# A change to a kernel

A Trainium2 kernel in Tile for eight cores. Each change is traced through the code before it is run; then its result is given, and at the end why.

## The inputs

From the reference program:

~~~python
D_MODEL = 1024
BATCH = 1
SEQ = 1024
DEPTH = 1
MEM_LEN = 256
POOL_WIDTH = 512
POOL_GROUPS = 4
POOL_GROUP_DIM = POOL_WIDTH // POOL_GROUPS
POOL_WINDOWS = (2, 4, 8, 16)
MEM_HEADS = 4
MEM_HEAD_DIM = 128
MEM_WIDTH = MEM_HEADS * MEM_HEAD_DIM
RWKV_HEAD_DIM = 64
RWKV_WIDTH = D_MODEL
RWKV_HEADS = RWKV_WIDTH // RWKV_HEAD_DIM
DECAY_LORA = 64
ICLR_LORA = 64
VRES_LORA = 32
GATE_LORA = 128
RWKV_COLS = 3 * RWKV_WIDTH + DECAY_LORA + ICLR_LORA + GATE_LORA
N_BRANCH = 3
OFF_Q = POOL_WIDTH
OFF_RWKV = OFF_Q + MEM_WIDTH
OFF_GATE = OFF_RWKV + RWKV_COLS
IN_COLS = OFF_GATE + N_BRANCH * D_MODEL
D_FF = 2816
CONV_WIDTH = 3
NORM_EPS = 1e-6
LNX_EPS = 64e-5
L2_EPS = 1e-12
kernel_name = "hybrid_pool_rwkv7_memxattn_convffn"
~~~

The reference program's inputs, by name, type and shape, before any split over the cores:

~~~text
x: bfloat16 [1, 1024, 1024]
mem: bfloat16 [1, 256, 1024]
mem_norm: bfloat16 [1024]
norm_mix_pre: bfloat16 [1, 1024]
norm_mix_post: bfloat16 [1, 1024]
w_in: bfloat16 [1, 1024, 7424]
mu_shift: bfloat16 [1, 3328]
pool_w: bfloat16 [1, 4, 128, 128]
pool_b: bfloat16 [1, 512]
pool_scale: bfloat16 [1, 512]
w_proj_pool: bfloat16 [1, 512, 1024]
w_mem_kv: bfloat16 [1, 1024, 1024]
w_proj_mem: bfloat16 [1, 512, 1024]
w0: bfloat16 [1, 1024]
w_up_decay: bfloat16 [1, 64, 1024]
a0: bfloat16 [1, 1024]
w_up_a: bfloat16 [1, 64, 1024]
w_up_g: bfloat16 [1, 128, 1024]
k_k: bfloat16 [1, 1024]
k_a: bfloat16 [1, 1024]
r_k: bfloat16 [1, 16, 64]
ln_x_w: bfloat16 [1, 1024]
ln_x_b: bfloat16 [1, 1024]
v0: bfloat16 [0, 1024]
w_down_v: bfloat16 [0, 1024, 32]
w_up_v: bfloat16 [0, 32, 1024]
w_proj_rwkv: bfloat16 [1, 1024, 1024]
gate_b: bfloat16 [1, 3, 1024]
w_o: bfloat16 [1, 1024, 1024]
norm_ffn_pre: bfloat16 [1, 1024]
norm_ffn_post: bfloat16 [1, 1024]
w_ffn_up: bfloat16 [1, 1024, 5632]
conv_w: bfloat16 [1, 3, 5632]
conv_b: bfloat16 [1, 5632]
w_ffn_down: bfloat16 [1, 2816, 1024]
~~~

## The kernel

This version passes the check below. Parts that the changes do not touch are left out, as marked.

~~~python
import concourse.bass as bass
import concourse.tile as tile
from concourse import mybir
from concourse.replica_groups import PhysicalAddress, get_dma_mask_from_physical, logical_to_physical_core_id
from concourse.kernels.custom_comms.mesh import tile_mesh_allgather_device, tile_mesh_alltoall_device
BF = mybir.dt.bfloat16
F32 = mybir.dt.float32
I32 = mybir.dt.int32
U8 = mybir.dt.uint8
AL = mybir.AluOpType
AF = mybir.ActivationFunctionType
AX = mybir.AxisListType
# ... lines 13 to 19 left out
ALL = [list(range(8))]
# ... lines 21 to 37 left out
def kernel(tc: tile.TileContext, ins: dict, outs: list) -> None:
    nc = tc.nc
    mm = nc.tensor.matmul
    V = nc.vector
    A = nc.scalar
    G = nc.gpsimd
    cst = tc.alloc_tile_pool(name="cst", bufs=1)
    mnp = tc.alloc_tile_pool(name="mnp", bufs=1)
    psp = tc.alloc_tile_pool(name="psp", bufs=1, space=bass.MemoryType.PSUM)
    OFFS = dict(hA=0, hB=9216, wr=18432, wl=30720, wq=49472, wp=57664, mem=65856, wkv=69952)
    o_ = 34816
    for n_, sz in (("kva", 4096), ("vm", 2048), ("pr", 2048), ("prT", 2048), ("qT", 1024), ("kvo", 512), ("mn", 2048)):
        OFFS[n_] = o_
        o_ += sz
    assert o_ <= 49472
    o_ = 72000
    for n_, sz in (("mT", 4096), ("hp", 2368), ("zp", 2368), ("ic", 2080), ("s2", 2368), ("s4", 1792), ("pool_t", 1056)):
        OFFS[n_] = o_
        o_ += sz
    assert o_ <= 88384, o_
    OFFS["s8"] = OFFS["mT"]
    OFFS["s16"] = OFFS["mT"] + 1216
    OFFS.update(wpr=49472, wo=33088, wpp=0, wpm=8192)
# ... lines 61 to 65 left out
    for n_, sz in (("AR", 4096), ("Arb", 2048), ("Ark", 2048), ("MT", 2048), ("RP", 2048),
                   ("vtok", 2048), ("btok", 2048), ("ktok", 2048), ("SS", 2176), ("Bt", 2048), ("ke", 2048), ("Kt", 2048), ("GT", 2048),
                   ("X0", 2048), ("XT0", 2048), ("TPa", 2048), ("TPb", 2048), ("Aak", 2048), ("wdec", 256), ("wgu", 256), ("WC", 64)):
        OFFS[n_] = nb
        nb += sz
    RE = nb
    OFFS.update({"zr0": SL[0], "zr1": SL[1], "zr2": SL[2], "zr3": SL[3], "zr4": SL[4], "lor": SL[5], "sgd": SL[6],
# ... lines 73 to 75 left out
                 "t1_0": FS[0], "t1_1": SL[7], "t1_2": OFFS["vtok"], "t1_3": OFFS["Arb"], "t1_4": FS[2]})
    o_ = (RE + 63) // 64 * 64
    TG = o_
    for n_, sz in (("tgs", 6272), ("tgr", 6272), ("m0", 2112)):
        OFFS[n_] = o_
        o_ += sz
    OFFS["lz"] = OFFS["tgr"] + 2304
    OFFS["yo"] = SL[0]
    UPO = [16384, 24576, 65856, 74048, OFFS["Bt"], OFFS["X0"]] + [RB + 8192 * i for i in range(5)]
    WDO = [RB + 40960 + 4096 * i for i in range(5)] + [49472 + 4096 * i for i in range(4)] + [16384, 20480]
    assert WDO[4] + 4096 <= OFFS["Bt"], (WDO[4], OFFS["Bt"])
    o_ = 0
    for n_, sz in (("mg", 2112), ("sqo", 2112), ("og", 2112), ("x1", 2112), ("x1g", 2112), ("h2", 2112)):
        OFFS[n_] = o_
        o_ += sz
    assert o_ <= 65856
    OFFS["ofl"] = OFFS["mg"]
    OFFS["ob"] = OFFS["og"]
    o_ = TG
    for n_, sz in (("act", 5632), ("c0", 3072), ("c1", 3072), ("d0", 1024)):
        OFFS[n_] = o_
        o_ += sz
    OFFS["d1"] = o_
    o_ += 1024
    def T(name, shape, dt, off=None, **kw):
        return mnp.tile(list(shape), dt, name=name, offset=OFFS[name] if off is None else off, **kw)
    nb_ = {"d": 0, "s": 0, "g": 0}
    def big(name, dt=F32):
        nb_["d"] ^= 1
        return psp.tile([128, 1024], dt, name=name, offset=4096 * nb_["d"])
    def one(name):
        nb_["s"] ^= 1
        return psp.tile([128, 512], F32, name=name, offset=2048 * (4 + nb_["s"]))
    def side(name, shape=(128, 512), dt=F32, tag=None):
        if tag is None:
            nb_["g"] ^= 1
            tag = "tg"[nb_["g"]]
        return psp.tile(list(shape), dt, name=name, offset=2048 * (6 if tag == "g" else 7))
# ... lines 114 to 137 left out
    for i, n in enumerate(["w0", "a0", "k_k", "k_a"]):
# ... lines 139 to 145 left out
    def wdma(out, in_, after=None):
# ... lines 147 to 193 left out
    def rstd1(ssum, name, n, eps):
        t = cst.tile([128, 1], F32, name=name)
        G.tensor_scalar(t[:], ssum, 1.0 / n, eps, AL.mult, AL.add)
# ... lines 197 to 200 left out
    def rows(i):
        return slice(64 * i, 64 * i + 64)
    def keepwarm(n, name):
        d_ = one(name)
# ... lines 205 to 216 left out
    A.activation(rsx[:, 8:9], ss[:, 8:9], AF.Abs_reciprocal_sqrt, scale=1.0 / 1024, bias=epst[:])
    keepwarm(7, "wu0")
    pG = side("pG", (128, 1024), BF)
# ... lines 220 to 239 left out
    dgx = T("dg8", [128, 128], BF, OFFS["tgr"])
# ... lines 241 to 244 left out
    with tc.collective(replica_groups=ALL, shared_outs=h8 + [lz[:]], sems=5) as cc:
        incs = []
        for kh in range(2):
            px = one(f"px8{kh}")
# ... lines 249 to 251 left out
            for j in range(2):
                ks = slice(4 * kh + 2 * j, 4 * kh + 2 * j + 2)
                V.tensor_tensor(hown[:, ks, :], px[:, 256 * j:256 * j + 256].rearrange("p (k c) -> p k c", k=2),
                                prg[:, ks].unsqueeze(2).to_broadcast([128, 2, 128]), AL.mult)
                incs.append(cc.remote_dma_broadcast_einops(h8[2 * kh + j], hown[:, ks, :].rearrange("p k c -> p (k c)"),
                                                           remote_sem=cc.sems[2 * kh + j], repeat="R p c -> S p R c"))
# ... lines 258 to 260 left out
        V.scalar_tensor_tensor(cblk[:], bones[:], -1.0 / 64, ident[:], AL.mult, AL.add)
# ... lines 262 to 287 left out
        plz = side("plz")
# ... lines 289 to 291 left out
        lzc = A.activation(lzo[:], plz[:, 0:256], AF.Copy)
        G.memset(msk65[:], 1.0)
        G.memset(msk65[:, :, 0:1], 0.0)
        incs.append(cc.remote_dma_broadcast_einops(lz[:], lzo[:], remote_sem=cc.sems[4], repeat="R p c -> S p R c"))
        for sem_, inc_, t_ in zip(cc.sems, incs, h8 + [lz[:]]):
            cc.wait_inc(sem_, inc_, acquire=[t_])
    TP += [idfill(f"TP{k}", OFFS["TPa" if k % 2 else "TPb"]) for k in range(1, 3)]
    for g in range(4):
        G.memset(ic[:, g, 17:130], 1.0 / (2 << g))
    for t_, o_ in ((2, OFF_R + 2048),):
        wdma(out=wr[t_][:], in_=w_in[:, bass.ds(pid_s * 128 + o_, 128)].rearrange("(k p) c -> p k c", p=128), after=lzc)
# ... lines 303 to 323 left out
    for t_, o_ in ((wq, OFF_Q), (wp, 0)):
        for i in range(2):
            wdma(out=t_[:, 4 * i:4 * i + 4], in_=w_in[512 * i:512 * i + 512, o_:o_ + 512].rearrange("(k p) c -> p k c", p=128))
# ... lines 327 to 331 left out
    pA = side("pA", (128, 1024), BF)
# ... lines 333 to 335 left out
    V.tensor_scalar(prd[:, 0:5], prm[:, 0:5], -1.0, 1.0, AL.mult, AL.add)
# ... lines 337 to 339 left out
    V.tensor_scalar(prd[:, 9:10], prm[:, 8:9], -0.5, 1.0, AL.mult, AL.add)
    mT = T("mT", [128, 8, 256], BF)
    dmt = [T(f"dm{t}", [128, 128], BF, OFFS["mn"] + 256 * t) for t in range(2)]
# ... lines 343 to 347 left out
    for g in range(4):
        V.tensor_scalar(ic[:, g, 0:17], tio[:, 0:17], pcol[:, 0:1], float(2 << g), AL.add, AL.min)
# ... lines 350 to 352 left out
    HS = [slice(0, 512), slice(512, 1024)]
# ... lines 354 to 361 left out
        o.e, o.name, o.dur, o.deps, o.fn, o.al, o.bonus, o.at, o.lag = e, name, dur, list(deps), fn, al, bonus, at, lag
# ... lines 363 to 389 left out
    op("A", "xTc", .95, ["pxo"], lambda: A.activation(xT[:, :, 2:130], PS["pxo"][:].rearrange("p (k c) -> p k c", k=8), AF.Copy), use=["pxo"])
# ... lines 391 to 405 left out
    for t in (2, 3, 4):
        for i in H2:
            def f(t=t, i=i):
                A.activation(L(T1[t][0], *f1k)[:, HS[i]], PS[f"z{t}{i}"][:], AF.Copy, scale=prd[:, PM[t]:PM[t] + 1])
            op("A", f"t1_{t}{i}", .54, [f"z{t}{i}_6"] + T1[t][1], f, use=[f"z{t}{i}"])
            def f(t=t, i=i):
# ... lines 412 to 414 left out
                V.scalar_tensor_tensor(z[:, o + 1:o + 512], PS[f"z{t}{i}"][:, 0:511], mu_, t1[:, o + 1:o + 512], AL.mult, AL.add)
                if i == 0:
                    V.tensor_copy(z[:, 0:1], t1[:, 0:1])
                else:
                    V.scalar_tensor_tensor(z[:, 512:513], PS[f"z{t}0"][:, 511:512], mu_, t1[:, 512:513], AL.mult, AL.add)
            op("V", f"mix{t}{i}", .70, [f"t1_{t}{i}"] + ([f"z{t}0_6"] if i else []), f, use=[f"z{t}{i}", f"z{t}0"])
    def lmix_ops(t, nm, t1n, zn, deps):
        for i in H2:
            def f(i=i):
                t1 = L(t1n, *f1k)
                A.activation(t1[:, HS[i]].rearrange("p (r c) -> p r c", r=4), lz[:, 4 * i:4 * i + 4, t * 128:t * 128 + 128], AF.Copy, scale=prd[:, t:t + 1])
            op("A", f"{nm}t{i}", .55, ["lz"] + deps, f)
            def f(i=i):
# ... lines 428 to 433 left out
                V.scalar_tensor_tensor(z3[:, r0:r1, 1:128], src[:, r0:r1, 0:127], prm[:, t:t + 1], t3[:, r0:r1, 1:128], AL.mult, AL.add)
                s0 = max(r0, 1)
                V.scalar_tensor_tensor(z3[:, s0:r1, 0:1], src[:, s0 - 1:r1 - 1, 127:128], prm[:, t:t + 1], t3[:, s0:r1, 0:1], AL.mult, AL.add)
# ... lines 437 to 440 left out
    for i in H2:
        sl = HS[i]
        def f(sl=sl):
# ... lines 444 to 447 left out
        op("A", f"tw{i}", .57, [f"pw{i}"], lambda i=i, sl=sl: A.activation(L("tw", *f1k)[:, sl], PS[f"pw{i}"][:], AF.Tanh, scale=0.5, bias=prd[:, 5:6]), use=[f"pw{i}"])
        op("G", f"sg{i}", .6, [f"tw{i}"], lambda i=i, sl=sl: G.tensor_scalar(sg65[:, 8 * i:8 * i + 8, 1:65], b8(TL["tw"][:, sl]), 0.5, 0.5, AL.mult, AL.add))
        def f(i=i):
            cum = L("cum", [128, 16, 65], F32)
            fl = lambda t_: t_[:, 8 * i:8 * i + 8].rearrange("p c t -> p (c t)")
            V.tensor_tensor_scan(fl(cum), fl(msk65), fl(sg65), 0.0, AL.mult, AL.add)
        op("V", f"scan{i}", 1.13, [f"sg{i}"], f)
        op("P", f"pa{i}", .22, [f"lorg{i}"], lambda i=i, sl=sl: mm(PS[f"pa{i}"][:], wdec[64:128, :], TL["lor"][64:128, sl], start=True, stop=True), al=F5(f"pa{i}"))
        op("A", f"ta{i}", .57, [f"pa{i}", "lm0", "lm1"], lambda i=i, sl=sl: A.activation(L("ta", *f1k)[:, sl], PS[f"pa{i}"][:], AF.Tanh, scale=0.5, bias=prd[:, 6:7]), use=[f"pa{i}"])
        op("G", f"na{i}", .52, [f"ta{i}"], lambda sl=sl: G.tensor_scalar(L("na", *bf1k)[:, sl], TL["ta"][:, sl], -0.5, -0.5, AL.mult, AL.add))
        op("A", f"sq{i}", .55, [f"mix2{i}"], lambda sl=sl: A.activation(L("sq", *bf1k)[:, sl], TL["zr2"][:, sl], AF.Square, scale=prd[:, 7:8]))
# ... lines 459 to 463 left out
    def f():
        x, y, t = nkt
        V.tensor_scalar(x[:], PS["pkk"][:, 0:16], 1e-12, None, AL.add)
        V.tensor_scalar(y[:].bitcast(I32), x[:].bitcast(I32), -0.5, float(0x5F3759DF), AL.mult, AL.add)
        for _ in range(2):
            V.tensor_tensor(t[:], y[:], y[:], AL.mult)
            V.scalar_tensor_tensor(t[:], t[:], -0.5, x[:], AL.mult, AL.mult)
            V.scalar_tensor_tensor(y[:], t[:], 1.5, y[:], AL.add, AL.mult)
        V.tensor_copy(L("nkb", [128, 16, 64], BF, OFFS["ke"])[:], y[:].unsqueeze(2).to_broadcast([128, 16, 64]))
# ... lines 473 to 477 left out
    for i in H2:
        sl, cs = HS[i], slice(8 * i, 8 * i + 8)
        op("P", f"pbk{i}", .25, ["nk"], lambda i=i: head_bcast(PS[f"pbk{i}"], TL["nkb"], 4 * i, 4), al=F5(f"pbk{i}"))
        op("A", f"W65{i}", .53, [f"scan{i}"], lambda cs=cs: A.activation(L("W65", [128, 16, 65], BF)[:, cs], TL["cum"][:, cs], AF.Exp, scale=-CDEC))
        op("A", f"Wi{i}", .53, [f"scan{i}"], lambda cs=cs: A.activation(L("Wi", [128, 16, 64], BF)[:, cs], TL["cum"][:, cs, 1:65], AF.Exp, scale=CDEC))
        op("G", f"AR1{i}", 1.04, [f"mix3{i}", f"W65{i}"], lambda sl=sl, cs=cs: G.tensor_tensor(L("AR", [128, 2, 16, 64], BF)[:, 1, cs], b8(TL["zr3"][:, sl]), TL["W65"][:, cs, 1:65], AL.mult))
        op("V", f"kk{i}", .66, [f"mix2{i}", f"pbk{i}"], lambda i=i, sl=sl: V.scalar_tensor_tensor(L("kk", *bf1k)[:, sl], TL["zr2"][:, sl], prd[:, 7:8], PS[f"pbk{i}"][:], AL.mult, AL.mult), use=[f"pbk{i}"])
        op("V", f"b1{i}", .34, [f"kk{i}", f"na{i}"], lambda sl=sl: V.tensor_tensor(L("b1", *bf1k)[:, sl], TL["kk"][:, sl], TL["na"][:, sl], AL.mult))
        op("V", f"AR0{i}", .34, [f"kk{i}", f"W65{i}"], lambda sl=sl, cs=cs: V.tensor_tensor(L("AR", [128, 2, 16, 64], BF)[:, 0, cs], b8(TL["kk"][:, sl]), TL["W65"][:, cs, 0:64], AL.mult))
        op("V", f"Bt{i}", .34, [f"b1{i}", f"Wi{i}"], lambda sl=sl, cs=cs: V.tensor_tensor(L("Bt", [128, 16, 64], BF)[:, cs], b8(TL["b1"][:, sl]), TL["Wi"][:, cs], AL.mult))
        op("V", f"fk{i}", .42, [f"ta{i}", "pkk"], lambda sl=sl: V.tensor_scalar(L("fk", *bf1k)[:, sl], TL["ta"][:, sl], prd[:, 8:9], prd[:, 9:10], AL.mult, AL.add))
        op("V", f"ke{i}", .34, [f"mix2{i}", f"fk{i}", "pbk0", "pbk1"], lambda sl=sl: V.tensor_tensor(L("ke", *bf1k)[:, sl], TL["zr2"][:, sl], TL["fk"][:, sl], AL.mult))
        op("V", f"Kt{i}", .34, [f"ke{i}", f"Wi{i}"], lambda sl=sl, cs=cs: V.tensor_tensor(L("Kt", [128, 16, 64], BF)[:, cs], b8(TL["ke"][:, sl]), TL["Wi"][:, cs], AL.mult))
        op("G", f"rkr{i}", 1.06, ["ke0", "ke1", f"mix3{i}"], lambda sl=sl: G.tensor_tensor(L("rkr", *bf1k)[:, sl], TL["zr3"][:, sl], TL["ke"][:, sl], AL.mult))
    def f():
        WC = TL["WC"] = T("WC", [128, 16], F32)
        A.activation(WC[:], TL["cum"][:, :, 64], AF.Exp, scale=-CDEC)
# ... lines 495 to 517 left out
    for b_ in range(3):
        for i in H2:
            key = f"gt{b_}{i}"
# ... lines 521 to 523 left out
            op("A", f"tgs{b_}{i}", .57, [f"{key}_3", "lp0"], lambda b_=b_, i=i, key=key: A.activation(
                tgs[:, 4 * i:4 * i + 4, b_, 2:130], PS[key][:].rearrange("p (r c) -> p r c", r=4), AF.Tanh, scale=0.5, bias=prd[:, 24 + b_:25 + b_]), use=[key])
            gall.append(f"tgs{b_}{i}")
    def f():
        G.tensor_copy(tgs[:, 1:8, :, 0:2], tgs[:, 0:7, :, 128:130])
        tgr = W["tgr"] = T("tgr", [128, 8, 3, 130], BF)
        tile_mesh_alltoall_device(tc, tgr[:].rearrange("p r b c -> p r (b c)"), tgs[:].rearrange("p r b c -> p r (b c)"), replica_groups=ALL)
# ... lines 531 to 533 left out
    for h in H2:
# ... lines 535 to 548 left out
        op("A", f"Arb{h}", .48, [f"gR{h}_1", "mix30", "mix31"], lambda h=h: A.activation(L("Arb", hq, BF)[:, h], q8(PS[f"gR{h}"][:]), AF.Copy), use=[f"gR{h}"])
# ... lines 550 to 557 left out
        op("V", f"Aak{h}", .6, [f"gK{h}0"], lambda h=h: V.tensor_tensor(L("Aak", hq, BF)[:, h], q8(PS[f"gK{h}0"][:]), bc8(mb_up), AL.mult), use=[f"gK{h}0"])
        op("A", f"Ark{h}", .48, [f"gK{h}1", "mix30", "mix31"], lambda h=h: A.activation(L("Ark", hq, BF)[:, h], q8(PS[f"gK{h}1"][:]), AF.Copy), use=[f"gK{h}1"])
# ... lines 560 to 566 left out
    for k in range(1, 6):
        mk = hu(mlev[k][:], k, 0).unsqueeze(1).to_broadcast([128, 8, 32 >> k, 1 << k])
        if k >= 3:
            def f(k=k):
                TP.append(idfill(f"TP{k}", OFFS["TPa" if k % 2 else "TPb"]))
            op("G", f"TP{k}", .98, [f"pxX{k - 2}{h}" for h in H2] + [f"pxT{k - 2}{h}" for h in H2] + ([f"TP{k - 1}"] if k > 3 else []), f)
        for h in H2:
# ... lines 574 to 581 left out
            if k < 5:
# ... lines 583 to 586 left out
                op("A", f"evX{k}{h}", .28, [f"pxX{k}{h}"], lambda k=k, h=h: A.activation(hc(X[:, h], k, 0), hc(q8(PS[f"pxX{k}{h}"][:]), k, 0), AF.Copy), use=[f"pxX{k}{h}"])
# ... lines 588 to 591 left out
            op("A", f"evXT{k}{h}", .28, [f"pxT{k}{h}"] + ([f"pxX{k}{h}"] if k < 5 else []), lambda k=k, h=h: A.activation(
                hc(XT[:, h], k, 1), hc(q8(PS[f"pxT{k}{h}"][:]), k, 1), AF.Copy), use=[f"pxT{k}{h}"])
# ... lines 594 to 601 left out
    op("A", "AZa", .96, ["psA"] + azd, lambda: [A.activation(L("AZ", *AZs)[:, h, :, 0, :], tv("psA")[:, :, h, :], AF.Copy) for h in H2], use=["psA"])
    op("P", "ptb", .5, ["Bt0", "Bt1"], lambda: tok_mm("ptb", TL["Bt"]), al=B1("ptb"))
    op("V", "btok", .6, ["ptb", "mix20", "mix21"], lambda: V.tensor_copy(L("btok", *tks)[:], tv("ptb")), use=["ptb"])
    op("P", "ptk", .5, ["Kt0", "Kt1"], lambda: tok_mm("ptk", TL["Kt"]), al=B1("ptk"))
    op("V", "ktok", .6, ["ptk"], lambda: V.tensor_copy(L("ktok", *tks)[:], tv("ptk")), use=["ptk"])
    for i in H2:
# ... lines 608 to 612 left out
        op("A", f"vtok{i}", .48, [f"pv{i}", "mix20", "mix21"], lambda i=i: A.activation(L("vtok", *tks)[:, 4 * i:4 * i + 4].rearrange("p q h v -> p (q h v)"), PS[f"pv{i}"][:], AF.Copy), use=[f"pv{i}"])
    for h in H2:
# ... lines 615 to 618 left out
        op("A", f"AZz{h}", .48, [f"pz{h}"] + azd, lambda h=h: A.activation(L("AZ", *AZs)[:, h, :, 1, :], q8(PS[f"pz{h}"][:]), AF.Copy), use=[f"pz{h}"])
# ... lines 620 to 622 left out
    for u in H2:
        qs = slice(4 * u, 4 * u + 4)
        for h in H2:
# ... lines 626 to 630 left out
            op("V", f"PQa{h}{u}", .34, [key, "sg0", "sg1"], lambda h=h, qs=qs, key=key: V.tensor_copy(L("PQ", *PQs)[:, h, qs, 0, :], q4(PS[key][:])[:, :, 0, :]), use=[key])
            op("A", f"PQz{h}{u}", .30, [key, "sg0", "sg1"], lambda h=h, qs=qs, key=key: A.activation(L("PQ", *PQs)[:, h, qs, 1, :], q4(PS[key][:])[:, :, 1, :], AF.Copy), use=[key])
        pqa, pqz = [f"PQa{h}{u}" for h in H2], [f"PQz{h}{u}" for h in H2]
        for p in H2:
# ... lines 635 to 644 left out
            op("A", "MT" + up, .31, ["pM" + up], lambda p=p, up=up, qs=qs, e4=e4: A.activation(L("MT", hq, BF)[:, p, qs, :], e4("pM" + up), AF.Copy), use=["pM" + up])
            def f(p=p, o4=o4, qr=qr, up=up):
                for h in H2:
                    for q in qr:
                        o_ = o4("pN" + up, h, q)
                        mm(o_, TL["btok"][rows(p), q, h, :], TL["PQ"][rows(p), h, q, 1, :], start=True, stop=False)
                        mm(o_, TL["ktok"][rows(p), q, h, :], TL["vtok"][rows(p), q, h, :], start=False, stop=True)
# ... lines 652 to 661 left out
            op("A", "RP" + up, .31, ["pR" + up], lambda p=p, up=up, qs=qs, e4=e4: A.activation(L("RP", hq, BF)[:, p, qs, :], e4("pR" + up), AF.Copy), use=["pR" + up])
            def f(p=p, o4=o4, qr=qr, up=up):
                for h in H2:
                    for q in qr:
                        o_ = o4("pY" + up, h, q)
                        mm(o_, TL["PQ"][rows(p), h, q, 1, :], TL["Arb"][rows(p), h, q, :], start=True, stop=False)
                        mm(o_, TL["vtok"][rows(p), q, h, :], TL["Ark"][rows(p), h, q, :], start=False, stop=True)
            op("P", "pY" + up, .35, pqz + ["ArbG0", "ArbG1", "ArkG0", "ArkG1", "vtok0", "vtok1"], f, al=F5("pY" + up))
            op("A", "Yb" + up, .31, ["pY" + up, "WC", "Wi0", "Wi1", "W650", "W651"], lambda p=p, up=up, qs=qs, e4=e4: A.activation(
                L("Yb", [128, 8, 2, 64], F32)[:, qs, p, :], e4("pY" + up), AF.Copy), use=["pY" + up])
    op("V", "S0", .1, ["NW00"], lambda: V.tensor_copy(L("SS", [128, 17, 64], BF)[:, 1, :], TL["NW"][:, 0, 0, :]))
    for c in range(1, 16):
        q, p = divmod(c, 2)
        u = c // 8
        if c < 15:
# ... lines 677 to 680 left out
            op("V", f"S{c}", .2, [f"pS{c}", f"NW{u}{p}"], lambda c=c, q=q, p=p: V.scalar_tensor_tensor(
                TL["SS"][:, c + 1, :], PS[f"pS{c}"][:, 0:64], TL["WC"][:, c:c + 1], TL["NW"][:, p, q, :], AL.mult, AL.add), use=[f"pS{c}"], bonus=4)
        def f(c=c, q=q, p=p, u=u):
            if c == 1:
                mm(PS["ya0"][:, 0:64], zer[:, 0:128], zer[:, 0:64], start=True, stop=True)
            for h in H2:
                o_ = PS[f"ya{u}"][rows(h), (c % 8) * 64:(c % 8 + 1) * 64]
                mm(o_, TL["SS"][rows(h), c, :], TL["RP"][rows(h), p, q, :], start=True, stop=False)
                mm(o_, TL["SS"][rows(h), c, :], TL["AR"][rows(h), 1, c, :], start=False, stop=True)
        op("P", f"ya_{c}", .14, [f"S{c - 1}", f"RP{u}{p}"] + ([f"ya_{c - 1}"] if c not in (1, 8) else []), f, al=F5(f"ya{u}") if c in (1, 8) else None, use=[f"ya{u}"])
    lmix_ops(1, "lg", "t1_1", "zr1", ["AR00", "AR01", "AR10", "AR11", "scan0", "scan1", "Bt0", "Bt1"])
    for i in H2:
        sl = HS[i]
        op("A", f"sgd{i}", .52, [f"lg{i}"], lambda sl=sl: A.activation(L("sgd", *bf1k)[:, sl], TL["zr1"][:, sl], AF.Tanh, scale=0.5))
        op("G", f"sgdG{i}", .52, [f"sgd{i}"], lambda sl=sl: G.tensor_scalar(TL["sgd"][:, sl], TL["sgd"][:, sl], 0.5, 0.5, AL.mult, AL.add))
        op("P", f"pgu{i}", .22, [f"sgdG{i}", "d_mem"], lambda i=i, sl=sl: mm(PS[f"pgu{i}"][:], wgu[:], TL["sgd"][:, sl], start=True, stop=True), al=F5(f"pgu{i}"))
        op("A", f"gg{i}", .48, [f"pgu{i}", "b10", "b11"], lambda i=i, sl=sl: A.activation(L("gg", *bf1k)[:, sl], PS[f"pgu{i}"][:], AF.Copy), use=[f"pgu{i}"])
        op("A", f"ggw{i}", .57, [f"pgu{i}", "lp0", "pw0", "pw1", "pa0", "pa1"], lambda i=i, sl=sl: A.activation(L("ggw", *bf1k)[:, sl], PS[f"pgu{i}"][:], AF.Copy, scale=prm[:, 10:11]), use=[f"pgu{i}"])
        op("P", f"pb{i}", .22, [f"rkr{i}", "lp1"], lambda i=i, sl=sl: mm(PS[f"pb{i}"][:], bonr[:], TL["rkr"][:, sl], start=True, stop=True), al=F5(f"pb{i}"))
        op("V", f"bon{i}", .6, [f"pb{i}", f"mix4{i}", "ke0", "ke1", "kk0", "kk1", "sq0", "sq1"], lambda i=i, sl=sl: V.tensor_tensor(L("bon", *bf1k)[:, sl], PS[f"pb{i}"][:], TL["zr4"][:, sl], AL.mult), use=[f"pb{i}"])
        for j in H2:
            s4_ = slice(512 * i + 256 * j, 512 * i + 256 * j + 256)
            op("V", f"bo2{i}{j}", .4, [f"bon{i}", f"gg{i}", "lp0"], lambda s4_=s4_: V.scalar_tensor_tensor(
                TL["bon"][:, s4_], TL["bon"][:, s4_], prm[:, 11:12], TL["gg"][:, s4_], AL.add, AL.mult))
# ... lines 705 to 714 left out
    for i in H2:
        sl = HS[i]
        def f(i=i, sl=sl):
            V.tensor_tensor(L("y", *bf1k)[:, sl], PS[f"ya{i}"][:], TL["Yb"][:, 4 * i:4 * i + 4].rearrange("p q a t -> p (q a t)"), AL.add)
# ... lines 719 to 728 left out
        op("V", f"yg{i}", .34, [f"y{i}", f"ggw{i}"] + pqall, lambda sl=sl: V.tensor_tensor(L("yg", *bf1k)[:, sl], TL["y"][:, sl], TL["ggw"][:, sl], AL.mult))
        op("P", f"pby{i}", .25, [f"ny{i}"], lambda i=i: head_bcast(PS[f"pby{i}"], TL[f"ny{i}b"], 0, 4), al=F5(f"pby{i}"))
        op("V", f"y1{i}", .6, [f"yg{i}", f"pby{i}"], lambda i=i, sl=sl: V.tensor_tensor(L("y1", *bf1k)[:, sl], TL["yg"][:, sl], PS[f"pby{i}"][:], AL.mult), use=[f"pby{i}"])
        op("V", f"yo{i}", .34, [f"y1{i}", f"bo2{i}0", f"bo2{i}1", "lor0", "lor1", "lorg0", "lorg1"], lambda i=i, sl=sl: V.tensor_tensor(
            yo_()[:, 4 * i:4 * i + 4, 2:130], TL["y1"][:, sl].rearrange("p (r c) -> p r c", r=4), TL["bon"][:, sl].rearrange("p (r c) -> p r c", r=4), AL.add))
    yrecv = cst.tile([128, 8, 130], BF, name="yrecv")
    def f():
        yo = TL["yo"]
        TL["yoc"] = G.tensor_copy(yo[:, 1:8, 0:2], yo[:, 0:7, 128:130])
        inc = ycc[1].remote_dma_broadcast_einops(yrecv[:], yo[:], remote_sem=ycc[1].sems[0], rearrange="R P S F -> S P R F")
        ycc[1].wait_inc(ycc[1].sems[0], inc, acquire=[yrecv[:]])
# ... lines 740 to 742 left out
    def f():
        ycc.append(tc.collective(replica_groups=ALL, shared_outs=[yrecv[:]], sems=1))
# ... lines 745 to 749 left out
    def f():
        G.tensor_scalar(rm[:], ss[:, 9:11], 1.0 / 1024, 1e-6, AL.mult, AL.add)
        G.tensor_tensor(rm[:], rm[:], halfneg[:].to_broadcast([128, 2]), AL.pow)
    op("G", "rm", .9, ["msq0", "msq1"], f)
    op("V", "dmt", .33, ["rm"], lambda: [V.tensor_scalar(dmt[t][:], ident[:], rm[:, t:t + 1], None, AL.mult) for t in H2])
    op("G", "wkvm", 1.9, ["d_wkv", "lp0"], lambda: G.tensor_tensor(wkv[:], wkv[:], prm[:, 20:28].unsqueeze(2).to_broadcast([128, 8, 128]), AL.mult))
    for t in H2:
        for kh in H2:
# ... lines 758 to 763 left out
            op("A", f"mT{t}{kh}", .48, [key], lambda t=t, kh=kh, key=key: A.activation(
                mT[:, 4 * kh:4 * kh + 4, t * 128:(t + 1) * 128], PS[key][:].rearrange("p (k c) -> p k c", k=4), AF.Copy), use=[key])
# ... lines 766 to 771 left out
    op("A", "kvo", .26, ["pkv"], lambda: A.activation(kvo[:], PS["pkv"][:, 0:256], AF.Copy), use=["pkv"])
    op("C", "kva", .3, ["kvo"], lambda: tile_mesh_allgather_device(tc, kva[:], kvo[:], "R p c -> S p R c", replica_groups=ALL), lag=4.5)
# ... lines 774 to 790 left out
    op("A", "qT", .48, ["q7"], lambda: A.activation(qT[:].rearrange("p a b -> p (a b)"), PS["pq_"][:], AF.Copy), use=["pq_"])
# ... lines 792 to 796 left out
    op("A", "vm", .9, ["pvm"], lambda: A.activation(vm[:].rearrange("p a b c -> p (a b c)"), PS["pvm"][:], AF.Copy), use=["pvm"])
    for g2 in H2:
# ... lines 799 to 807 left out
        def f(g2=g2, key=key):
            for i in H2:
                hh = 2 * g2 + i
                A.activation(pr[:, hh, :], PS[key][:, i * 256:(i + 1) * 256], AF.Exp, scale=sc, bias=mx[:, hh:hh + 1], accum_out=sme[:, hh:hh + 1])
# ... lines 812 to 822 left out
        op("A", f"prT{g2}", .48, [f"ppt{g2}"], lambda g2=g2: A.activation(
            prT[:, 4 * g2:4 * g2 + 4].rearrange("p a b -> p (a b)"), PS["ppt"][:, 512 * g2:512 * g2 + 512], AF.Copy), use=["ppt"])
# ... lines 825 to 829 left out
    op("A", "oT", .48, ["po1"], lambda: A.activation(oT[:, :, 2:130], PS["po"][:].rearrange("p (a b) -> p a b", a=4), AF.Copy), use=["po"])
    def f():
        G.tensor_copy(hx[:, 0:8].rearrange("p (a b) -> p a b", b=2), oT[:, :, 128:130])
        G.tensor_copy(hx[:, 8:24].rearrange("p (a b) -> p a b", b=2), xT[:, :, 128:130])
        tile_mesh_allgather_device(tc, hxr[:, 1:9, :], hx[:], "R p c -> S p R c", replica_groups=ALL)
# ... lines 835 to 848 left out
    for g2 in H2:
# ... lines 850 to 857 left out
        op("A", f"zp{g2}", .31, [f"{key}_3"], lambda g2=g2, key=key: A.activation(zp[:, 2 * g2:2 * g2 + 2, :], PS[key][:, 0:292].rearrange("p (a b) -> p a b", a=2), AF.Copy), use=[key])
    op("G", "s2", 1.36, ["zp0", "zp1"], lambda: G.tensor_tensor(s2[:, :, 1:146], zp[:, :, 1:146], zp[:, :, 0:145], AL.add))
    op("G", "s4", 1.04, ["s2"], lambda: G.tensor_tensor(s4[:, :, 3:146], s2[:, 1:4, 3:146], s2[:, 1:4, 1:144], AL.add))
    def f():
        s8 = L("s8", [128, 2, 146], F32)
        G.tensor_tensor(s8[:, :, 7:146], s4[:, 1:3, 7:146], s4[:, 1:3, 3:142], AL.add)
    op("G", "s8", .72, ["s4", "pkv"], f)
    def f():
        s8, s16 = TL["s8"], L("s16", [128, 1, 146], F32)
        G.tensor_tensor(s16[:, :, 15:146], s8[:, 1:2, 15:146], s8[:, 1:2, 7:138], AL.add)
# ... lines 868 to 872 left out
    for g2 in H2:
# ... lines 874 to 878 left out
        def f(g2=g2, key=key):
            for i in H2:
                g = 2 * g2 + i
                A.activation(mix[:, g, :], PS[key][:, i * 130:(i + 1) * 130], AF.Identity, scale=prm[:, 16 + g:17 + g], bias=prd[:, 12 + g:13 + g])
# ... lines 883 to 885 left out
    for n_, (c0, cn) in enumerate(CB):
        for br in H2:
# ... lines 888 to 895 left out
            def f(c0=c0, cn=cn, br=br, key=key):
                V.scalar_tensor_tensor(mtp[:, br, 0:cn, :], W["tgr"][:, c0:c0 + cn, 2 * br, :], 1.0, PS[key][:, 0:cn * 130].rearrange("p (a b) -> p a b", a=cn), AL.add, AL.mult)
            op("V", f"mtp{c0}{br}", .47, [f"{key}_{cn - 1}", "tgr"] + ([f"m0{CB[n_ - 1][0]}"] if n_ else []), f, use=[key])
        def f(c0=c0, cn=cn):
            m0 = W["m0"] = L("m0", [128, 8, 130], BF)
            V.tensor_tensor(m0[:, c0:c0 + cn, :], mtp[:, 0, 0:cn, :], mtp[:, 1, 0:cn, :], AL.add)
        op("V", f"m0{c0}", .28, [f"mtp{c0}0", f"mtp{c0}1"], f)
    gfpost = cst.tile([128, 1024], BF, name="gfpost")
# ... lines 904 to 912 left out
    def load_up(j, after=None):
        t = T(f"up{j}", [128, 8, 2, 256], BF, UPO[j])
        for gv in range(2):
            wdma(out=t[:, :, gv, :], in_=wup[:, gv * DFF + j * 256:gv * DFF + (j + 1) * 256].rearrange("(k p) c -> p k c", p=128), after=after)
        upw[j] = t
    def load_dn(j, after=None):
# ... lines 919 to 923 left out
    gmm = [f"gt{b_}{i}_3" for b_ in range(3) for i in H2]
    hused = zall + gmm + ["hp"]
    aA = [f"ArbG{h}" for h in H2] + [f"gK{h}{i}" for h in H2 for i in H2] + ["ptb", "ptk", "rkr0", "rkr1", "pt50", "pt51"]
    op("S", "gfpost", 0.8, zall, lambda: wdma(out=gfpost[:], in_=ins["norm_ffn_post"][0:1, :].to_broadcast([128, 1024])), bonus=50)
# ... lines 928 to 953 left out
    free = {"P": 16.0, "A": 18.2, "V": 21.8, "G": 19.2, "S": 30.0, "C": 0.0}
# ... lines 955 to 958 left out
    PRI = {"h0": 23.41, "h1": -17.9, "h2": -7.95, "h3": -34.78, "lz": 85.02, "d_r": 0.68, "d_v": -3.99, "d_g0": -50.88, "d_par": 31.12, "d_mem": -58.94, "d_g1": -55.88,
# ... lines 960 to 1005 left out
           "pyb60_1": -71.42, "mtp60": -43.31, "pyb61_0": -46.47, "pyb61_1": -49.84, "mtp61": -7.91, "m06": -38.46, "gfpost": 161.34, "up1": -79.73, "wpr": -23.26,
# ... lines 1007 to 1052 left out
            free[e] = end
        if e == "C":
            free["G"] = end
            free["C"] = end + o.lag
        for k in set(o.use):
            nuse[k] -= 1
            lastuse[k] = max(lastuse.get(k, 0.0), end)
            if nuse[k] == 0:
                bankfree[where[k]] = lastuse[k] + (.15 if e != "P" else 0.0)
        ready.remove(n)
        for s in succ[n]:
            ndep[s] -= 1
            if ndep[s] == 0:
                ready.append(s)
    assert len(done) == len(ORDER), [n for n in ORDER if n not in done]
    for it in plan:
        if it[0] == "kw":
            d_ = psp.tile([128, 512], F32, name=f"kw{it[3]}", offset=2048 * it[1])
            for _ in range(it[2]):
                mm(d_[:], zer[:, 0:128], zer[:], start=True, stop=True)
        elif it[0] == "alloc":
            key, shape, dt = it[1]
            PS[key] = psp.tile(list(shape), dt, name=key, offset=2048 * it[2])
        else:
            fn = OPS[it[1]].fn
            if fn:
                fn()
    yoc = TL["yoc"]
    free_run[0] = True
    for j in range(11):
        load_dn(j, yoc)
        if j + 3 >= 4 and j + 3 <= 10:
            load_up(j + 3, yoc)
    m0, wpr, wo = W["m0"], W["wpr"], W["wo"]
    fb = sorted(range(8), key=lambda b: bankfree[b])
    pO = [psp.tile([128, 512], F32, name=f"pO{i}", offset=2048 * fb[i]) for i in range(3)]
    def po_ap(c0, n=1):
        b = c0 // 3
        return pO[b][:, (c0 - 3 * b) * 130:(c0 - 3 * b + n) * 130]
    prmb = T("prmb", [128, 8, 130], BF, 84000)
    G.tensor_copy(prmb[:], prm[:, 36:44].unsqueeze(2).to_broadcast([128, 8, 130]))
    for c0, cn in CB:
        mm(po_ap(c0, cn), zer[:, 0:128], zer[:, 0:cn * 130], start=True, stop=False)
    mg = T("mg", [128, 8, 130], BF)
    for c0, cn in CB:
        p_ = psp.tile([128, 512], F32, name=f"pyr{c0}", offset=2048 * fb[3 + c0 // 3])
        for i in range(cn):
            for k in range(8):
                mm(p_[:, i * 130:(i + 1) * 130], wpr[:, k, (c0 + i) * 128:(c0 + i + 1) * 128], yrecv[:, k, :], start=(k == 0), stop=(k == 7))
        V.scalar_tensor_tensor(mg[:, c0:c0 + cn, :], W["tgr"][:, c0:c0 + cn, 1, :], 1.0, p_[:, 0:cn * 130].rearrange("p (a b) -> p a b", a=cn), AL.add, AL.mult)
        V.tensor_tensor(mg[:, c0:c0 + cn, :], mg[:, c0:c0 + cn, :], m0[:, c0:c0 + cn, :], AL.add)
    for c0, cn in CB:
        for ct in range(8):
            for k in range(c0, c0 + cn):
                mm(po_ap(ct), wo[:, k, ct * 128:(ct + 1) * 128], mg[:, k, :], start=False, stop=(k == 7 and ct in (2, 5, 7)))
    def chan_rsqrt(srcs, n, name):
        ps = one(name)
        for i, s_ in enumerate(srcs):
            mm(ps[:, 0:130], onesb[:], s_, start=(i == 0), stop=(i == len(srcs) - 1))
        rb = cst.tile([128, 130], BF, name=name + "b")
        A.activation(rb[:], ps[:, 0:130], AF.Abs_reciprocal_sqrt, scale=1.0 / n, bias=epst[:])
        return rb
    sqo = T("sqo", [128, 8, 130], BF)
    og = T("og", [128, 8, 130], BF)
    for c0, cn in CB:
        v3 = po_ap(c0, cn).rearrange("p (a b) -> p a b", a=cn)
        A.activation(sqo[:, c0:c0 + cn, :], v3, AF.Square)
        V.tensor_tensor(og[:, c0:c0 + cn, :], v3, prd[:, 16 + c0:16 + c0 + cn].unsqueeze(2).to_broadcast([128, cn, 130]), AL.mult)
    r1 = chan_rsqrt([sqo[:, i, :] for i in range(8)], 4096, "n1")
    keepwarm(4, "wu2")
    x1 = T("x1", [128, 8, 130], BF)
    x1g = T("x1g", [128, 8, 130], BF)
    KA, KB = slice(0, 6), slice(6, 8)
    def rb_(r, n):
        return r[:].unsqueeze(1).to_broadcast([128, n, 130])
    V.tensor_tensor(og[:, KA], og[:, KA], rb_(r1, 6), AL.mult)
    G.tensor_tensor(og[:, KB], og[:, KB], rb_(r1, 2), AL.mult)
    V.tensor_tensor(x1[:, KA], og[:, KA], xT[:, KA], AL.add)
    gx = G.tensor_tensor(x1[:, KB], og[:, KB], xT[:, KB], AL.add)
    A.activation(sqo[:, KA], x1[:, KA], AF.Square)
# ... lines 1133 to 1139 stand in the diff
        for gv in range(2):
            for k in ks:
                mm(p0[gv][:, i * 130:(i + 1) * 130], upw[0][:, k, gv, i * 128:(i + 1) * 128], x1g[:, k, :], start=(k == 0), stop=(k == 7))
    px1 = psp.tile([128, 1024], BF, name="px1", offset=4096)
    for k in range(8):
        nc.tensor.transpose(px1[:, k * 128:(k + 1) * 128], x1[:, k, 2:130], ident[:])
    up0(0, range(6))
    for k in range(8):
# ... lines 1148 to 1153 stand in the diff
    V.tensor_scalar(r2[:, 0:2], r2[:, 0:2], pcol[:, 1:2], None, AL.mult)
    h2 = T("h2", [128, 8, 130], BF)
    for sl in (slice(0, 3), slice(3, 8)):
        V.tensor_tensor(h2[:, sl], x1g[:, sl], rb_(r2, sl.stop - sl.start), AL.mult)
    s0 = [T(f"s0{gv}", [128, 2, 130], F32, OFFS[("sqo", "mg")[gv]]) for gv in range(2)]
    c_ = [T(f"c0{gv}", [128, 2, 128], F32, OFFS[f"c{gv}"]) for gv in range(2)]
    d_ = [T(f"d0{gv}", [128, 2, 128], BF, OFFS[f"d{gv}"]) for gv in range(2)]
    for gv in range(2):
        V.tensor_tensor(s0[gv][:], p0[gv][:, 0:260].rearrange("p (i t) -> p i t", i=2), rb_(r2, 2), AL.mult)
    for gv in range(2):
        for i in range(2):
            ct = gv * 22 + i
# ... lines 1166 to 1175 stand in the diff
        for half in range(2):
            sl = slice(half * 512, half * 512 + 512)
# ... lines 1178 to 1190 stand in the diff
                for k in range(8):
                    mm(pua[i][gv], upw[j][:, k, gv, i * 128:(i + 1) * 128], h2[:, k, :], start=(k == 0), stop=(k == 7))
        if j >= 3:
            down(j - 3)
        dp = d_
        c_ = [T(f"c{j}{gv}", [128, 2, 128], F32, OFFS[f"c{gv}"] + 1024 * (j % 3)) for gv in range(2)]
        d_ = [T(f"d{j}{gv}", [128, 2, 128], BF, OFFS[f"d{gv}"] + 512 * (j % 2)) for gv in range(2)]
        for i in range(2):
            for gv in range(2):
                ct, pu = gv * 22 + 2 * j + i, pua[i][gv]
                A.activation(c_[gv][:, i, :], pu[:, 2:130], AF.Identity, scale=cvw[:, 88 + ct:89 + ct], bias=prm[:, 44 + ct:45 + ct])
                V.scalar_tensor_tensor(c_[gv][:, i, :], pu[:, 1:129], cvw[:, 44 + ct:45 + ct], c_[gv][:, i, :], AL.mult, AL.add)
            for gv in range(2):
                ct, pu = gv * 22 + 2 * j + i, pua[i][gv]
                V.scalar_tensor_tensor(d_[gv][:, i, :], pu[:, 0:128], cvw[:, ct:ct + 1], c_[gv][:, i, :], AL.mult, AL.add)
            if j == 10:
                A.activation(d_[0][:, i], d_[0][:, i], AF.Gelu_apprx_tanh)
# ... lines 1208 to 1215 stand in the diff
    down(9)
    for i in range(2):
        for half in range(2):
            mm(pF[half][:], act[:, 20 + i, :], wdw[20 + i][:, HS[half]], start=False, stop=(i == 1))
    A.activation(warm[:, 1:2], d_[0][:, 0, 0:1], AF.Abs_reciprocal_sqrt)
    pgf = T("ofl", [128, 512], F32)
    ob = T("ob", [128, 1024], BF)
    for i in range(2):
        A.activation(junk[:, HS[i]], pF[i][:], AF.Square, accum_out=ss[:, 11 + i:12 + i])
    V.tensor_scalar(ss[:, 13:14], ss[:, 11:12], 1.0 / 1024, 1e-6, AL.mult, AL.add)
# ... lines 1226 to 1238 stand in the diff
        phys = [logical_to_physical_core_id(arm.logical - rank + r, arm.node_id_4, trn_type="TRN2") for r in range(8)]
# ... lines 1240 to 1252 stand in the diff
        p_.release()
~~~

## The check

Each version is built for the chip and then run in the instruction-level simulator with its race detector on. The run must end, and the outputs must be finite and agree with the reference within bounds. A version can fail by a data race, a semaphore race, a deadlock, NaN or inf, wrong values, a read of memory that it has not written, or a refusal by the build. The simulator fills memory that was never written with NaN and refuses most reads of bytes that still belong to an earlier tile. Tile gives a tile its slot at its first write; tiles of one tag take their slots in the order in which the code first writes them, while other ready work may be reordered; a deadlock over slots is found when the kernel is built.

## Change 1, to the kernel above

~~~diff
--- before.py
+++ after.py
@@ -1133,7 +1133,7 @@
     A.activation(sqo[:, KB], x1[:, KB], AF.Square)
     V.tensor_tensor(x1g[:, KA], x1[:, KA], prmb[:, KA], AL.mult)
     V.tensor_tensor(x1g[:, KB], x1[:, KB], prmb[:, KB], AL.mult)
-    p0 = [side("pu00", tag="g"), one("pu01")]
+    p0 = [psp.tile([128, 512], F32, name=f"pu0{gv}", offset=2048 * (6 - 2 * gv)) for gv in range(2)]
     n2 = psp.tile([128, 512], F32, name="n2", offset=2048 * 7)
     act = T("act", [128, 22, 128], BF)
     def up0(i, ks):
@@ -1148,6 +1148,8 @@
         mm(n2[:, 0:130], onesb[:], sqo[:, k, :], start=(k == 0), stop=(k == 7))
     up0(0, range(6, 8))
     up0(1, range(8))
+    xrow = T("xrow", [128, 1024], BF, 81920)
+    A.activation(xrow[:], px1[:], AF.Copy)
     r2 = cst.tile([128, 130], BF, name="n2b")
     A.activation(r2[:], n2[:, 0:130], AF.Abs_reciprocal_sqrt, scale=1.0 / 1024, bias=epst[:])
     table(AF.Gelu_apprx_tanh)
@@ -1166,10 +1168,10 @@
             A.activation(c_[gv][:, i, :], s0[gv][:, i, 2:130], AF.Identity, scale=cvw[:, 88 + ct:89 + ct], bias=prm[:, 44 + ct:45 + ct])
             V.scalar_tensor_tensor(c_[gv][:, i, :], s0[gv][:, i, 1:129], cvw[:, 44 + ct:45 + ct], c_[gv][:, i, :], AL.mult, AL.add)
             V.scalar_tensor_tensor(d_[gv][:, i, :], s0[gv][:, i, 0:128], cvw[:, ct:ct + 1], c_[gv][:, i, :], AL.mult, AL.add)
-    oall = [T(f"oall{i}", [128, 8, n], BF, 33088 + 4096 * i) for i, n in enumerate((256, 768))]
+    oall = [T(f"oall{i}", [128, 8, n], BF, 33088 + 4096 * i) for i, n in enumerate((256,) * 4)]
     for o_ in oall:
         G.memset(o_[:], 0.0)
-    oblk = tc.collective(replica_groups=ALL, shared_outs=[o_[:] for o_ in oall], sems=2)
+    oblk = tc.collective(replica_groups=ALL, shared_outs=[o_[:] for o_ in oall], sems=4)
     occ = oblk.__enter__()
     pF = [psp.tile([128, 512], F32, name=f"pF{i}", offset=2048 * i) for i in range(2)]
     def down(j):
@@ -1178,13 +1180,13 @@
             for i in range(2):
                 kk_ = 2 * j + i
                 mm(pF[half][:], act[:, kk_, :], wdw[kk_][:, sl], start=(kk_ == 0), stop=(kk_ == 21))
-    xrow = T("xrow", [128, 1024], BF, OFFS["x1g"])
     for j in range(1, 11):
+        bk = ((6, 4), (7, 5), (2, 3))
         if j == 10:
-            pus = [[psp.tile([128, 512], F32, name=f"pu10{gv}0", offset=2048 * (2 + gv)) for gv in range(2)], [side("pu1001", tag="g"), one("pu1011")]]
+            pus = [[psp.tile([128, 512], F32, name=f"pu10{gv}{i}", offset=2048 * bk[i + 1][gv]) for gv in range(2)] for i in range(2)]
             pua = [[pus[i][gv][:, 0:130] for gv in range(2)] for i in range(2)]
         else:
-            pus = [side(f"pu{j}0", tag="gt"[j % 2]), one(f"pu{j}1")]
+            pus = [psp.tile([128, 512], F32, name=f"pu{j}{gv}", offset=2048 * bk[j % 3][gv]) for gv in range(2)]
             pua = [[pus[gv][:, i * 130:(i + 1) * 130] for gv in range(2)] for i in range(2)]
         for i in range(2):
             for gv in range(2):
@@ -1208,8 +1210,6 @@
             if i == 0:
                 A.activation(dp[0][:], dp[0][:], AF.Gelu_apprx_tanh)
                 V.tensor_tensor(act[:, 2 * j - 2:2 * j, :], dp[0][:], dp[1][:], AL.mult)
-        if j == 2:
-            A.activation(xrow[:], px1[:], AF.Copy)
     for i in range(2):
         V.tensor_tensor(act[:, 20 + i, :], d_[0][:, i], d_[1][:, i], AL.mult)
     down(8)
@@ -1226,13 +1226,14 @@
     V.tensor_tensor(pgf[:, HS[0]], pF[0][:], gfpost[:, HS[0]], AL.mult)
     rs3 = cst.tile([128, 1], F32, name="rs3")
     A.activation(rs3[:], ss[:, 12:13], AF.Abs_reciprocal_sqrt, scale=1.0 / 1024, bias=ss[:, 13:14])
-    CS = (slice(0, 256), slice(256, 1024))
-    for sl in (CS[0], slice(256, 512)):
+    CS = [slice(256 * i, 256 * i + 256) for i in range(4)]
+    for sl in CS[0:2]:
         V.scalar_tensor_tensor(ob[:, sl], pgf[:, sl], rs3[:], xrow[:, sl], AL.mult, AL.add)
     o1 = T("o1", [128, 512], BF, OFFS["ofl"] + 2048)
-    A.activation(o1[:], pF[1][:], AF.Copy, scale=rs3[:])
-    V.tensor_tensor(o1[:], o1[:], gfpost[:, HS[1]], AL.mult)
-    V.tensor_tensor(ob[:, HS[1]], o1[:], xrow[:, HS[1]], AL.add)
+    for i in range(2):
+        A.activation(o1[:, CS[i]], pF[1][:, CS[i]], AF.Copy, scale=rs3[:])
+        V.tensor_tensor(o1[:, CS[i]], o1[:, CS[i]], gfpost[:, CS[2 + i]], AL.mult)
+        V.tensor_tensor(ob[:, CS[2 + i]], o1[:, CS[i]], xrow[:, CS[2 + i]], AL.add)
     msched.__exit__(None, None, None)
     for arm in tc.SwitchCoreId([ET.Pool]):
         rank = arm.logical % 8
@@ -1240,13 +1241,13 @@
         dst = PhysicalAddress.from_phys(phys[0])
         masks = [get_dma_mask_from_physical(p_, phys[0]) for p_ in phys]
         assert phys[rank] == arm.pa.phys
-        for i in range(2):
+        for i in range(4):
             occ.remote_dma(oall[i][:, rank, :], ob[:, CS[i]], remote_sem=occ.sems[i], dma_engine_mask=masks[rank],
                            routing_id=dst.rid, pid=dst.pnc)
         if rank == 0:
-            for i in range(2):
+            for i in range(4):
                 occ.wait_inc(occ.sems[i], sum(m_.bit_count() for m_ in masks), acquire=[oall[i][:]])
-    for i in range(2):
+    for i in range(4):
         nc.sync.dma_start(out=outs[0][0, :, CS[i]].rearrange("(r p) c -> p r c", p=128), in_=oall[i][:])
     oblk.__exit__(None, None, None)
     for p_ in (psp, mnp, cst):
~~~

### Trace

1. The hunks, in order.
   - p0 changes from `side`/`one` to explicit banks: 6 for gv=0, 4 for gv=1.
   - xrow moves up to just after `up0(1, range(8))`, at byte 81920, `[128, 1024]` BF, written by ACT from px1 (bank 2).
   - oall goes from widths (256, 768) to four of 256, with 4 semaphores.
   - The old xrow at `OFFS["x1g"]` goes. pu tiles take banks from `bk = ((6, 4), (7, 5), (2, 3))`, j=10 included.
   - The xrow copy at j == 2 goes.
   - The tail (CS, o1, ob) is cut into 256-column pieces; remote sends, waits and output DMAs run over 4.

2. p0: `offset=2048 * (6 - 2 * gv)` gives 12288 (bank 6) and 8192 (bank 4), 2048 bytes each. n2 stays at bank 7 and px1 (`offset=4096`, 1024 × 2 bytes) fills bank 2 only. Is a neighbour still live in bank 4? The n1 statistic and keepwarm come from `one`, banks 4 and 5; n1 is consumed by the rb activation before x1 exists, and the keepwarm tile has no later printed reader. pO uses `fb[0..2]`, whose values are not printed; its readers are the sqo and og lines, all ahead of x1. Each p0 tile therefore has predecessors that finish without it. Closed by the og/x1 data chain.

3. xrow's bytes: 1024 × 2 = 2048, so it covers 81920 to 83968. prmb sits at 84000 with 8 × 130 × 2 = 2080 bytes, up to 86080. The gap there is 32 bytes, so that side is clear.

4. What lies below? Weight tiles come from `t = T(f"up{j}", [128, 8, 2, 256], BF, UPO[j])`, 8 × 2 × 256 × 2 = 8192 bytes per partition. `UPO = [16384, 24576, 65856, 74048, ...]` puts up2 at 65856–74048 and up3 at 74048–82240. xrow starts at 81920, which is 320 bytes inside up3. In elements the shared part is 3936 to 4095 of up3: k=7, gv=1, columns 96 to 255.

5. Is up3 dead or not yet loaded when xrow is written? The closing loop loads only `j + 3 >= 4`, so up4 to up10; up3 is loaded earlier, and the line that issues it is left out. Its readers are printed: at j=3, `mm(pua[i][gv], upw[j][:, k, gv, i * 128:(i + 1) * 128], h2[:, k, :], ...)` with k=7, gv=1 reads the shared columns for i=0 (96–127) and i=1 (128–255). These stand after the xrow write in program order. So up3 is live over the new write.

6. What does the slot rule do with this? A tile gets its slot at first write, and the earlier holder's release depends on all its accessors, which include the j=3 matmuls. So `A.activation(xrow[:], px1[:], AF.Copy)` has to wait for the j=3 matmuls. Those read h2, h2 is made from x1g and r2, and r2 is produced by `A.activation(r2[:], n2[:, 0:130], ...)`, the next ACT instruction in the code. ScalarE is strict FIFO, so in code order the xrow copy holds r2 behind it: xrow waits for up3's release, up3's release for j=3, j=3 for h2, h2 for r2, r2 for xrow. That is a cycle.

7. Can reordering open it? If the scheduler lifts r2 ahead of xrow, h2 and j=1 go through on banks 7 and 5. At j=2, `bk[2]` = (2, 3), and pu20 in bank 2 needs px1 released, whose last reader is the xrow copy. So j=2's first matmuls wait on j=3's matmuls, which stand later on the same TensorE queue. Only moving j=3's 32 matmuls (banks 6 and 4) ahead of j=2's would escape. Nothing in the dataflow forbids that outright, since pu30 and pu31 need only p0's release. How far the schedule is pinned rests on `msched`, whose opening line is left out. In the earlier version xrow used x1g's bytes and its copy stood in j == 2, after x1g's readers; that order is gone.

8. Could the overlap surface instead as a read of overwritten weights? That would need the pool to hand out the 320 bytes while up3 has readers pending. The release rule ties the slot to those readers, so waiting is what the printed lines imply; a refused or corrupted read is the lesser possibility.

9. oall: 8 × 256 × 2 = 4096 each, at 33088, 37184, 41280, 45376, ending at 49472; the old pair also ended there. All four are memset before the collective opens. `sems=4` matches indices 0 to 3, each waited for by rank 0 with the sum of mask bits and each acquiring its own tile. No sharing between pieces.

10. PSUM rotation: j=1 (7,5), j=2 (2,3), j=3 (6,4), j=9 (6,4); j=10 uses bk[1] for i=0 and bk[2] for i=1. pF holds banks 0 and 1. No two tiles in use at once are assigned one bank by these tables, and every reuse waits on the former tile's readers.

11. Tail: ob columns 0–511 come from pgf; o1 pieces i=0,1 read pF[1] columns 0–255 and 256–511 and fill ob's CS[2] and CS[3]. All four sends find ob written. ScalarE and VectorE may read PSUM, and SBUF operands are of legal types. No fault here.

12. Weighing: banks, semaphores and tail close. The one fault is xrow's 320-byte overlap with live up3. It makes the early ACT copy wait on matmuls that depend on work behind it, so the forecast is a slot deadlock found at build. The remaining doubt is a scheduler free enough to run j=3 before j=2, or a pool that permits the overwrite.

Verdict before the run: it deadlocks (chance of passing: 12 in 100).

### Result

The version deadlocked.

~~~text
concourse.bass_interp.DeadlockException: Deadlock detected!
Tile xrow_2515 (needed by I-2516, InstActivation from kernel.py::1152) is waiting for a slot of tag 'offset=81920 bytes=2048 bufs=1 align_bytes=32' of pool 'mnp' (bufs=1); live tiles on the bytes of that tag's free slots: up3_1357.
If tiles on the same bytes must be live at the same time, give one of them other bytes, for example with offset= or a larger ring window.
Core 0, ins I-2518, InstActivation from kernel.py::1154 deadlocked waiting for instruction I-2516, InstActivation from kernel.py::1152 to start in instruction I-2518
Core 0, ins I-2519, InstActivation from kernel.py::214 deadlocked waiting for instruction I-2518, InstActivation from kernel.py::1154 to start in instruction I-2519
Core 0, ins I-2520, InstTensorScalarPtr from kernel.py::1156 deadlocked waiting for instruction I-2518, InstActivation from kernel.py::1154 to complete in instruction I-2520
Core 0, ins I-2522, InstTensorTensor from kernel.py::1159 deadlocked waiting for instruction I-2518, InstActivation from kernel.py::1154 to complete in instruction I-2522
Core 0, ins I-2522, InstTensorTensor from kernel.py::1159 deadlocked waiting for instruction I-2520, InstTensorScalarPtr from kernel.py::1156 to complete in instruction I-2522
Core 0, ins I-2523, InstTensorTensor from kernel.py::1159 deadlocked waiting for instruction I-2518, InstActivation from kernel.py::1154 to complete in instruction I-2523
Core 0, ins I-2523, InstTensorTensor from kernel.py::1159 deadlocked waiting for instruction I-2520, InstTensorScalarPtr from kernel.py::1156 to complete in instruction I-2523
Core 0, ins I-2523, InstTensorTensor from kernel.py::1159 deadlocked waiting for instruction I-2522, InstTensorTensor from kernel.py::1159 to start in instruction I-2523
Core 0, ins I-2530, InstTensorTensor from kernel.py::1164 deadlocked waiting for instruction I-2520, InstTensorScalarPtr from kernel.py::1156 to complete in instruction I-2530
[cut]
~~~

## Trying a fix

Steps 4 to 6 found it: xrow_2515 at offset=81920 waits for live up3_1357, and I-2518 (r2, line 1154) stands behind I-2516 (line 1152). xrow needs 2048 bytes already dead at the early copy; those of x1 are, its last readers being the transposes into px1.

~~~diff
--- before.py
+++ after.py
@@ -1149,5 +1149,5 @@
     up0(0, range(6, 8))
     up0(1, range(8))
-    xrow = T("xrow", [128, 1024], BF, 81920)
+    xrow = T("xrow", [128, 1024], BF, OFFS["x1"])
     A.activation(xrow[:], px1[:], AF.Copy)
     r2 = cst.tile([128, 130], BF, name="n2b")
~~~

xrow now covers 6336 to 8384, inside x1's 2112 bytes, above ob's end at 6272 and below x1g at 8448. Every reader of x1 (squares, x1g products, transposes) precedes the copy and needs neither r2 nor h2, so no cycle remains. Weight tiles placed by the printed tables stay clear. The remaining risk is a fault hidden behind this one, in the new bank table or the four-piece send; both recount cleanly. Chance of passing: 88 in 100.

The patched version passed the check.

The run confirms that xrow on x1's bytes removes the deadlock; it tested the hunks together only and proves none alone, and nothing ran on a chip. The patch cures the fault and keeps the early copy. The forecast's "Weight tiles placed by the printed tables stay clear" is false: `wpm=8192` starts inside xrow's 6336 to 8384. That tile is dead by then, since x1 and x1g already reuse those bytes.

## Why change 1 failed

The rule that decides the case is stated by the message: a tile placed by offset gets no bytes while an earlier tile on them is live, so its first write waits for that tile's last use. That is fatal where the last use itself depends on work queued behind the write.

Before the change, xrow lay on `OFFS["x1g"]` and was copied in the j == 2 trip. The readers of x1g stand ahead of that point and need nothing behind the copy, which protected these lines.

On a chip. The build stops while the instructions are being ordered, so no program exists and nothing reaches a chip.

The trace in hindsight. Steps 4 to 6 decided it and hold.

Step 7 is settled: its escape, `r2` lifted ahead and then j=3 ahead of j=2, was not taken, since the message shows `r2` waiting for the copy to start. Step 8's lesser possibility did not arise either; the tile was refused a slot.

Step 5 inferred up3's earlier load from a left-out line; the message's list of live tiles bears it out. Step 2 rested on `fb`, whose values are not printed. Step 12's finding that banks, semaphores and tail close agrees with the pass of the patched version, which leaves those hunks as they were.

To carry over. When a tile at a fixed byte offset is moved or written earlier, add up the byte range of every tile that may share its bytes, and check that no overlapped live tile's last use depends on the new write, whether through its data, through a slot that it holds up or through work queued behind it.
